# Gated S5, Mamba-2 and LRU branches followed by a sixteen-expert MoE

A Trainium2 kernel in Tile, and a series of changes to it. Each change is traced through the code, then its result is given.

The kernel normalises and modulates the input into split high and low parts `hxh` and `hxl`, and projects these with `proj`, which loads weights through `load_w` and runs `mm3` on the tensor engine into PSUM. Pool `p1` prepares the S5 branch and the convolutions, `p2` runs the chunked state-space branch in `states` and `chunk`, and `lru_tile` runs the recurrent branch with scans on the vector engine. Each call of `branch` multiplies one branch's output by its weights and a sigmoid gate; the first call starts the merge kept in `mgd`, and the other two add to it. Pools `p4` and `p5` then route tokens, run the experts with gathered rows and apply the final norm. Intermediate results pass through DRAM tiles of pool `dr`, and Tile orders all accesses by the dependencies it records and by slots per tag.

## The inputs

The reference program's inputs, by name, type and shape:

~~~text
x: float32 [1, 1024, 1024]
c: float32 [1, 1024]
ctx: float32 [1, 256, 1024]
c_ctx: float32 [1024]
w_mod: float32 [1, 1024, 6144]
b_mod: float32 [1, 6144]
norm1_g: float32 [1, 1024]
norm2_g: float32 [1, 1024]
w_in: float32 [1, 1024, 7200]
s5_lam_re: float32 [1, 2, 32, 64]
s5_lam_im: float32 [1, 2, 32, 64]
s5_log_step: float32 [1, 2, 32]
s5_b_re: float32 [1, 2, 32, 64, 16]
s5_b_im: float32 [1, 2, 32, 64, 16]
s5_c_re: float32 [1, 2, 32, 16, 64]
s5_c_im: float32 [1, 2, 32, 16, 64]
s5_d: float32 [1, 512]
s5_w_glu: float32 [1, 512, 2048]
m2_conv_w: float32 [1, 4, 1536]
m2_conv_b: float32 [1, 1536]
m2_dt_bias: float32 [1, 2, 16]
m2_a_log: float32 [1, 2, 16]
m2_d: float32 [1, 16]
m2_norm_g: float32 [1, 1024]
m2_w_out: float32 [1, 1024, 1024]
lru_conv_w: float32 [1, 4, 512]
lru_conv_b: float32 [1, 512]
lru_w_a: float32 [1, 2, 8, 64, 64]
lru_b_a: float32 [1, 2, 512]
lru_w_x: float32 [1, 2, 8, 64, 64]
lru_b_x: float32 [1, 2, 512]
lru_lam: float32 [1, 2, 512]
lru_w_out: float32 [1, 512, 1024]
w_o: float32 [1, 1024, 1024]
moe_w_router: float32 [1, 1024, 16]
moe_w1: float32 [1, 16, 1024, 1024]
moe_w3: float32 [1, 16, 1024, 1024]
moe_w2: float32 [1, 16, 1024, 1024]
final_norm_g: float32 [1024]
~~~

## The kernel

This version passes the check below. Parts that the changes do not touch are left out, as marked.

~~~python
import math
from contextlib import ExitStack
import concourse.bass as bass
import concourse.tile as tile
from concourse import mybir
from concourse._compat import with_exitstack
F32 = mybir.dt.float32
F32R = mybir.dt.float32r
U32 = mybir.dt.uint32
I32 = mybir.dt.int32
AF = mybir.ActivationFunctionType
ALU = mybir.AluOpType
AX = mybir.AxisListType
PSUM = bass.MemoryType.PSUM
DRAM = bass.MemoryType.DRAM
P = 128
D = 1024
KC = 8
S = 1024
SC = 256
ST = S + SC
EPS = 1e-6
WPRI = 1500
T5B = 7
ERAW = 26
S5B = {"Pm": 1, "Gt": 2, "co": 1, "si": 1, "rho": 1, "M": 2}
TWO_PI = 2.0 * math.pi
INV_2PI = 1.0 / TWO_PI
MAGIC = 1.5 * 2.0 ** 23
RC1 = 6.28125
RC2 = TWO_PI - RC1
OFF_U, OFF_Z, OFF_XBC, OFF_DT, OFF_XL, OFF_GL, OFF_G = 0, 512, 1536, 3072, 3104, 3616, 4128
def dap(t, off, dims):
    return bass.AP(tensor=t.tensor, offset=t.offset + off, ap=[list(d) for d in dims])
@with_exitstack
def backbone(ctx: ExitStack, tc: tile.TileContext, I, out, dbg=None, stop=None):
    nc = tc.nc
    V, A, G, T, Y = nc.vector, nc.scalar, nc.gpsimd, nc.tensor, nc.sync
    def emit(name, t, dt=F32):
        if dbg is None:
            return
        shape = tuple(t.shape)
        o = nc.dram_tensor("dbg_" + name, shape, dt, kind="ExternalOutput").ap()
        Y.dma_start(o, t)
        dbg.append("dbg_" + name)
    cp = ctx.enter_context(tc.tile_pool(name="const", bufs=1))
    dr = ctx.enter_context(tc.tile_pool(name="dram", bufs=1, space=DRAM))
    wstack = ctx.enter_context(ExitStack())
    wp = wstack.enter_context(tc.tile_pool(name="wp", bufs=2))
    psstack = ctx.enter_context(ExitStack())
    psp = psstack.enter_context(tc.tile_pool(name="psp", bufs=1, space=PSUM, reuse_waits="tile"))
    bankh = [lambda nm: psp.tile([P, 512], F32, tag="b", name=nm, bufs=5)]
    def bank(name):
        return bankh[0](name)
    def pbank(name):
        return psp.tile([P, 512], F32, tag="pp", name=name, bufs=3)
    ident = cp.tile([P, P], F32, name="ident")
    jp = cp.tile([P, P], F32, name="jp")
    G.iota(jp, pattern=[[1, P]], base=0, channel_multiplier=-1, allow_small_or_imprecise_dtypes=True)
    V.tensor_scalar(ident, jp, 0.0, None, op0=ALU.is_equal)
    mle = cp.tile([P, P], F32, name="mle")
    V.tensor_scalar(mle, jp, 0.0, None, op0=ALU.is_ge)
    mge = cp.tile([P, P], F32, name="mge")
    V.tensor_scalar(mge, jp, 0.0, None, op0=ALU.is_le)
    ones = cp.tile([P, P], F32, name="ones")
    V.memset(ones, 1.0)
    epsc = cp.tile([P, 1], F32, name="epsc")
    V.memset(epsc, EPS)
    hstack = ExitStack()
    hp = hstack.enter_context(tc.tile_pool(name="hp", bufs=1))
    hxh = hp.tile([P, KC, S], F32R, name="hxh")
    hxl = hp.tile([P, KC, S], F32R, name="hxl")
    cstack = ExitStack()
    hcp = cstack.enter_context(tc.tile_pool(name="hcp", bufs=1, reuse_waits="tile"))
    hch = hcp.tile([P, KC, SC], F32R, name="hch")
    hcl = hcp.tile([P, KC, SC], F32R, name="hcl")
    pcols = cp.tile([P, P], F32, name="pcols")
    ccols = cp.tile([P, 64], F32, name="ccols")
    with tc.tile_pool(name="pq", bufs=1, reuse_waits="tile") as pq:
        prow = pq.tile([P, P], F32, name="prow")
        PC = {}
# ... lines 82 to 88 left out
        crow = pq.tile([64, P], F32, name="crow")
# ... lines 90 to 95 left out
        V.tensor_copy(ccols, pb[:, P:P + 64])
    def pc(nm, k):
        return pcols[:, PC[nm] + k:PC[nm] + k + 1]
    with tc.tile_pool(name="p0", bufs=1, reuse_waits="tile") as p0:
        craw = p0.tile([P, KC, 2], F32, name="craw")
        Y.dma_start(craw[:, :, 0], dap(I["c"], 0, [[KC, P], [1, KC]]))
        Y.dma_start(craw[:, :, 1], dap(I["c_ctx"], 0, [[KC, P], [1, KC]]))
        scc = cp.tile([P, KC, 2], F32, name="scc")
        A.activation(scc, craw, AF.Silu)
        ss = p0.tile([P, 10], F32, name="ss")
        xhT = [p0.tile([P, ST], F32, name=f"xhT{k}") for k in range(KC)]
        xts = []
        for i in range(10):
            xt = p0.tile([P, D], F32, tag="xt", name=f"xt{i}", bufs=5)
# ... lines 110 to 112 left out
            jk = p0.tile([P, D], mybir.dt.bfloat16, tag="jk", name=f"jk{i}", bufs=1)
            A.activation(jk, xt, AF.Square, accum_out=ss[:, i:i + 1])
            v = p0.tile([P, 4], F32, tag="v", name=f"v{i}", bufs=3)
# ... lines 116 to 135 left out
        for j in range(KC):
            wm = p0.tile([P, 2048], F32, tag="wm", name=f"wm{j}", bufs=2)
# ... lines 138 to 140 left out
        mrow = p0.tile([2, 2048], F32, tag="wm", name="mrow", bufs=2)
# ... lines 142 to 148 left out
        modT = p0.tile([P, 16, 2], F32, name="modT")
        V.tensor_add(modT, pmt[:, 0:32].rearrange("p (k e) -> p k e", e=2),
                     pcols[:, PC["b_mod"]:PC["b_mod"] + 16][:, :, None].to_broadcast([P, 16, 2]))
        gs = p0.tile([P, 8, 2], F32, name="gs")
# ... lines 153 to 164 left out
    def load_w(src, ld, col, m, nk, nm):
        with tc.high_priority(offset=WPRI):
            raw = wp.tile([P, nk, m], F32, tag="raw", name="raw_" + nm, bufs=3)
            Y.dma_start(raw, dap(src, col, [[ld, P], [P * ld, nk], [1, m]]))
            hi = wp.tile([P, nk, m], F32R, tag="whi", name="whi_" + nm, bufs=2)
            lo = wp.tile([P, nk, m], F32R, tag="wlo", name="wlo_" + nm, bufs=2)
            A.copy(hi, raw)
            V.tensor_sub(lo, raw, hi.bitcast(F32))
        return hi, lo
    def mm3(ps, wh, wl, xh, xl, nk, first=True, last=True):
        for k in range(nk):
            T.matmul(ps, wh(k), xh(k), start=(first and k == 0), stop=False)
            T.matmul(ps, wh(k), xl(k), start=False, stop=False)
            T.matmul(ps, wl(k), xh(k), start=False, stop=(last and k == nk - 1))
    def proj(col, m, joint, nm, evac):
        hi, lo = load_w(I["w_in"], 7200, col, m, KC, nm)
        chunks = [(0, 512, hxh, hxl, 0), (512, 512, hxh, hxl, 512)]
        if joint:
            chunks.append((1024, 256, hch, hcl, 0))
        for (t0, n, xh, xl, s0) in chunks:
            ps = pbank(f"pj_{nm}_{t0}")
            mm3(ps[:m, :n], lambda k: hi[:, k, :], lambda k: lo[:, k, :], lambda k: xh[:, k, s0:s0 + n], lambda k: xl[:, k, s0:s0 + n], KC)
            with tc.high_priority(offset=WPRI):
                evac(ps, t0, n)
    s5_dram = dr.tile([4, P, S], F32, name="s5_dram")
    xcd = [dr.tile([P, 1283], F32, name=f"xcd{t}") for t in range(4)]
    gld = [dr.tile([P, S], F32, name=f"gld{t}") for t in range(4)]
    xbcd = [dr.tile([P, 2, S], F32, name=f"xbcd{t}") for t in range(4)]
    bcd = [dr.tile([P, 2, S], F32, name=f"bcd{t}") for t in range(4)]
    dt = cp.tile([P, 320], F32, name="dt")
    xed = dr.tile([10, P, 4, 512], F32, name="xed")
    btd = dr.tile([10, P, 256], F32, name="btd")
    szd = [dr.tile([P, 2, S], F32, name=f"szd{t}") for t in range(4)]
    dtb = cp.tile([32, 1], F32, name="dtb")
    Y.dma_start(dtb, dap(I["m2_dt_bias"], 0, [[1, 32], [1, 1]]))
    with tc.tile_pool(name="p1", bufs=1, reuse_waits="tile") as p1:
        NT = 19
        lam = p1.tile([P, 2, 32], F32, name="lam")
        pl = bank("pl")
        for e, nm in enumerate(("s5_lam_re", "s5_lam_im")):
            ln = p1.tile([32, 2, 64], F32, tag="ln", name=f"ln{e}", bufs=2)
# ... lines 206 to 208 left out
        step = p1.tile([P, 32], F32, name="step")
# ... lines 210 to 212 left out
        arai = p1.tile([P, 2, 32], F32, name="arai")
        V.tensor_mul(arai, lam, step[:, None, :].to_broadcast([P, 2, 32]))
        a8 = p1.tile([P, 2, 32], F32, name="a8")
        V.tensor_scalar(a8, arai, 8.0, None, op0=ALU.mult)
        nA = p1.tile([P, NT], F32, name="nA")
# ... lines 218 to 225 left out
        nJ = p1.tile([P, 160], F32, name="nJ")
# ... lines 227 to 230 left out
        pidx = p1.tile([64, 4], F32, name="pidx")
        G.iota(pidx[:, 0:1], pattern=[[1, 1]], base=0, channel_multiplier=1, allow_small_or_imprecise_dtypes=True)
        par = p1.tile([64, 2], F32, name="par")
# ... lines 234 to 238 left out
        eye16 = p1.tile([64, 16], F32, name="eye16")
        V.reduce_sum(eye16, ident[0:64, 0:64].rearrange("p (g o) -> p o g", o=16), axis=AX.X)
        d16 = p1.tile([64, 8], F32, name="d16")
        Y.dma_start(d16, dap(I["s5_d"], 0, [[1, 64], [64, 8]]))
        def sincos(ang, tmp, co, si):
            V.tensor_scalar(tmp, ang, INV_2PI, MAGIC, op0=ALU.mult, op1=ALU.add)
            V.tensor_scalar(tmp, tmp, MAGIC, None, op0=ALU.subtract)
            V.scalar_tensor_tensor(ang, tmp, -RC1, ang, op0=ALU.mult, op1=ALU.add)
            V.scalar_tensor_tensor(ang, tmp, -RC2, ang, op0=ALU.mult, op1=ALU.add)
            V.tensor_scalar(ang, ang, -math.pi, math.pi, op0=ALU.max, op1=ALU.min)
            A.activation(si, ang, AF.Sin)
            A.activation(tmp, ang, AF.Sin, scale=0.5)
            A.activation(tmp, tmp, AF.Square)
            V.tensor_scalar(co, tmp, -2.0, 1.0, op0=ALU.mult, op1=ALU.add)
        pw = p1.tile([P, 2, 32, NT], F32, name="pw")
        if True:
            shp = [P, 32, NT]
            q5 = lambda nm, n: p1.tile([P, 640], F32, tag="tt", name=nm, bufs=4)[:, 0:n]
            q4 = lambda nm, n: p1.tile([P, 512], F32, tag="td", name=nm, bufs=5)[:, 0:n]
# ... lines 258 to 283 left out
            cB = p1.tile([P, 3, 32, 16], F32, name="cB")
# ... lines 285 to 298 left out
            Cn = p1.tile([P, 2, 512], F32, name="Cn")
            for e, nm in enumerate(("s5_c_re", "s5_c_im")):
                cb_ = bank(f"cb{e}")
                for b in range(4):
                    ct_ = p1.tile([P, 2, 64], F32, tag="ln", name=f"cld{e}{b}", bufs=2)
# ... lines 304 to 307 left out
        ud = [dr.tile([P, 640], F32, name=f"ud{c}") for c in range(8)]
        yd = [dr.tile([P, 4, P], F32, name=f"yd{c}") for c in range(8)]
        def u_proj(ctile):
            u = p1.tile([P, 8, 160], F32, tag="ac", name=f"ush{ctile}", bufs=3)
            def ev(ps, t0, n):
                if t0 < S:
                    h = t0 // 512
                    A.copy(u[:, :, 32 + h:160:2], ps.rearrange("p (t w) -> p t w", w=64))
                else:
                    A.copy(u[:, :, 0:32], ps[:, :n].rearrange("p (c t) -> p t c", t=8))
            proj(OFF_U + ctile * P, P, True, f"u{ctile}", ev)
            for g in range(8):
                Y.dma_start(dap(ud[2 * ctile + g // 4], (g % 4) * 160 + 7 * 16 * 640, [[640, 16], [-16 * 640, 8], [1, 160]]), u[16 * g:16 * g + 16])
        rd = [dr.tile([64, 240], F32, name=f"rd{h}") for h in range(8)]
        st5 = {}
        def s5_tab(hb):
# ... lines 324 to 326 left out
            t5 = lambda nm, n=640: p1.tile([P, n], F32, tag="tt", name=f"{nm}{hb}", bufs=4)
# ... lines 328 to 330 left out
            co = p1.tile(sh3, F32, tag="co", name=f"co{hb}", bufs=S5B["co"])
            si = p1.tile(sh3, F32, tag="si", name=f"si{hb}", bufs=S5B["si"])
            V.tensor_mul(ang, a8[:, 1, gsl, None].to_broadcast(sh3), nJ[:, None, :].to_broadcast(sh3))
            sincos(ang, tmp, co, si)
            mc = p1.tile([P, 4, 32], F32, tag="mc", name=f"mc{hb}", bufs=1)
# ... lines 336 to 339 left out
            rho = p1.tile([P, 4, P], F32, tag="rho", name=f"rho{hb}", bufs=S5B["rho"])
            r8 = p1.tile([P, 4], F32, tag="r8", name=f"r8{hb}", bufs=2)
# ... lines 342 to 351 left out
            PT = [t5("pta"), t5("ptb")]
# ... lines 353 to 359 left out
            Pm = p1.tile([P, 2, 4, P], F32, tag="Pm", name=f"Pm{hb}", bufs=S5B["Pm"])
# ... lines 361 to 370 left out
            Gt = p1.tile([P, 2, 4, 144], F32, tag="Gt", name=f"Gt{hb}", bufs=S5B["Gt"])
# ... lines 372 to 389 left out
            rsb = p1.tile([64, 240], F32, tag="rsb", name=f"rsb{hb}", bufs=2)
# ... lines 391 to 399 left out
            M = p1.tile([P, 4, P], F32, tag="M", name=f"M{hb}", bufs=S5B["M"])
# ... lines 401 to 403 left out
        def s5_dat(hb):
            ctile, half = divmod(hb, 2)
            t5 = lambda nm, n=512: p1.tile([P, n], F32, tag="td", name=f"{nm}{hb}", bufs=5)
            co, si, rho, Pm, Gt, M = st5.pop(hb)
            U = p1.tile([P, 641], F32, tag="U", name=f"U{hb}", bufs=2)
# ... lines 409 to 414 left out
            fin = p1.tile([P, 2, 4], F32, tag="fin", name=f"fin{hb}", bufs=2)
            ta = p1.tile([P, 2, 4, 32], F32, tag="ta", name=f"ta{hb}", bufs=1)
# ... lines 417 to 434 left out
            W = [t5("wa"), t5("wb")]
# ... lines 436 to 461 left out
            ys = p1.tile([P, 4, P], F32, tag="td", name=f"ys{hb}", bufs=5)
            A.copy(ys, yp)
            Y.dma_start(yd[hb], ys)
            if half == 1:
                yl = p1.tile([P, 8, P], F32, tag="ac", name=f"yl{ctile}", bufs=3)
                for g in range(8):
                    Y.dma_start(yl[16 * g:16 * g + 16], dap(yd[2 * ctile + g // 4], (g % 4) * P, [[512, 16], [16 * 512, 8], [1, P]]))
                yn = p1.tile([P, S], F32, tag="ac", name=f"yn{ctile}", bufs=3)
                A.activation(yn.rearrange("p (h t w) -> p t w h", h=2, t=8), yl.rearrange("p t (w h) -> p t w h", h=2), AF.Gelu_apprx_tanh)
                Y.dma_start(s5_dram[ctile], yn)
        def conv_proj(col, wcol, bias, nm, func, dst, tok=None):
            xp = p1.tile([P, 1286], F32, tag="xp", name="xp_" + nm, bufs=2)
            G.memset(xp[:, 0:2], 0.0)
            G.memset(xp[:, 1026:1029], 0.0)
            G.memset(xp[:, 1285:1286], 0.0)
            def ev(ps, t0, n):
                o = 2 + t0 if t0 < S else 1029
                A.copy(xp[:, o:o + n], ps[:, :n])
            proj(col, P, True, nm, ev)
            ac = p1.tile([P, 1283], F32, tag="ac", name="ac_" + nm, bufs=3)
# ... lines 482 to 492 left out
            for (c0, n) in ((8, 2), (0, 4), (4, 4)):
# ... lines 494 to 497 left out
                ts_ = p1.tile([P, 512], F32, tag="td", name=f"ts_{nm}{c0}", bufs=5)
# ... lines 499 to 504 left out
        def xl_task(t):
            conv_proj(OFF_XL + t * P, lambda k: ccols[:, 48 + 4 * k + t:49 + 4 * k + t], pc("lcb", t), f"xl{t}", None, lambda ac: Y.dma_start(xcd[t], ac))
        def gl_task(t):
            def ev(ps, t0, n):
                gt = p1.tile([P, 512], F32, tag="td", name=f"gt{t}_{t0}", bufs=5)
                A.activation(gt, ps, AF.Gelu_apprx_tanh)
                Y.dma_start(gld[t][:, t0:t0 + n], gt)
            proj(OFF_GL + t * P, P, False, f"gl{t}", ev)
        def xb_store(t, ac):
            if t < 8:
                Y.dma_start(xbcd[t // 2][:, t % 2, :], ac[:, 0:S])
                return
            for gg in range(2):
                for cpy in range(2):
                    Y.dma_start(bcd[2 * (t % 2) + gg][64 * cpy:64 * cpy + 64, (t - 8) // 2, :], ac[64 * gg:64 * gg + 64, 0:S])
        def xb_task(t):
            conv_proj(OFF_XBC + t * P, lambda k: ccols[:, 12 * k + t:12 * k + t + 1], pc("m2cb", t), f"xb{t}", AF.Silu, lambda ac: xb_store(t, ac), t)
        def dt_task():
            dtT = p1.tile([32, ST], F32, tag="ac", name="dtT", bufs=3)
            def dt_ev(ps, t0, n):
                A.activation(dtT[:, t0:t0 + n], ps[:32, :n], AF.Identity, bias=dtb)
            proj(OFF_DT, 32, True, "dt", dt_ev)
            pd = bank("pd")
            for c in range(10):
                T.transpose(pd[:, c * 32:c * 32 + 32], dtT[:, c * P:(c + 1) * P], ident[:32, :32])
            V.tensor_copy(dt, pd[:, 0:320])
# ... lines 531 to 549 left out
    def softplus(x, n, pool, nm):
        t = [pool.tile([P, n], F32, tag=f"sp{q}", name=f"sp{q}_{nm}", bufs=1) for q in range(3)]
        A.activation(t[0], x, AF.Abs)
        A.activation(t[0], t[0], AF.Exp, scale=-1.0)
        V.tensor_scalar(t[1], t[0], 2.0, None, op0=ALU.add)
        V.reciprocal(t[1], t[1])
        V.tensor_mul(t[0], t[0], t[1])
        V.tensor_mul(t[1], t[0], t[0])
        V.tensor_scalar(t[2], t[1], 1.0 / 15.0, None, op0=ALU.mult)
        for q in (13, 11, 9, 7, 5, 3):
            V.scalar_tensor_tensor(t[2], t[2], 1.0 / q, t[1], op0=ALU.add, op1=ALU.mult)
        V.scalar_tensor_tensor(t[2], t[2], 1.0, t[0], op0=ALU.add, op1=ALU.mult)
        V.tensor_scalar(t[1], x, 0.0, None, op0=ALU.max)
        V.scalar_tensor_tensor(x, t[2], 2.0, t[1], op0=ALU.mult, op1=ALU.add)
    lru_dram = dr.tile([4, P, S], F32, name="lru_dram")
    modd = dr.tile([4, D], F32, name="modd")
    m2_dram = [dr.tile([P, 2, S], F32, name=f"m2_dram{g}") for g in range(4)]
    rowsd = dr.tile([4, 2, 4, S], F32, name="rowsd")
    rbd = dr.tile([1, S], F32, name="rbd")
    with tc.tile_pool(name="p2", bufs=1, reuse_waits="tile") as p2:
        n3 = [P, 10, 2, 16]
        softplus(dt, 320, p2, "d")
        dtv = dt.rearrange("p (c d h) -> p c d h", c=10, d=2)
        arow = p2.tile([P, 32], F32, name="arow")
        Y.dma_start(arow, dap(I["m2_a_log"], 0, [[0, P], [1, 32]]))
        A.activation(arow, arow, AF.Exp)
        la = p2.tile(n3, F32, name="la")
        V.scalar_tensor_tensor(la.rearrange("p c d h -> p c (d h)"), dt.rearrange("p (c e) -> p c e", c=10), -1.0,
                               arow[:, None, :].to_broadcast([P, 10, 32]), op0=ALU.mult, op1=ALU.mult)
        lf = la.rearrange("p c d h -> p (c d h)")
        pA = bank("pA")
        T.matmul(pA[:, 0:320], mle, lf, start=True, stop=True)
        pT = bank("pT")
        T.matmul(pT[:, 0:320], ones, lf, start=True, stop=True)
        pB = bank("pB")
        T.matmul(pB[:, 0:320], mge, lf, start=True, stop=True)
        XA = p2.tile(n3, F32, name="XA")
        for d, pp_ in ((0, pA), (1, pB)):
            V.tensor_copy(XA[:, :, d], pp_[:, 0:320].rearrange("p (c d h) -> p c d h", c=10, d=2)[:, :, d])
        At = p2.tile(n3, F32, name="At")
        V.tensor_copy(At.rearrange("p c d h -> p (c d h)"), pT[:, 0:320])
        dtd = p2.tile(n3, F32, name="dtd")
        V.tensor_sub(dtd, At, XA)
        V.tensor_scalar(dtd, dtd, 0.0, None, op0=ALU.min)
        A.activation(dtd, dtd, AF.Exp)
        V.tensor_mul(dtd, dtd, dtv)
        decS = p2.tile([P, 10, 16], F32, name="decS")
        A.activation(decS[0:64, 0:2], At[0:64, 8:10, 0], AF.Exp)
# ... lines 598 to 600 left out
        rw = p2.tile([32, S], F32, tag="Sn", name="rw", bufs=2)
# ... lines 602 to 608 left out
        Dc = p2.tile([P, 8], F32, name="Dc")
        for hh in range(2):
            Y.dma_start(Dc[64 * hh:64 * hh + 64, :], dap(I["m2_d"], hh, [[0, 64], [2, 8]]))
        ssum = p2.tile([P, S], F32, name="ssum")
        cf = lambda k: (8, 9)[k] if k < 2 else k - 2
        cb = lambda k: (9, 8)[k] if k < 2 else 9 - k
        def states():
            Sp = None
            v16 = lambda t: t.rearrange("p (h e) -> p h e", h=16)
            for k in range(9):
                st = [bank(f"st{k}_{q}") for q in range(2)]
                for d, c in ((0, cf(k)), (1, cb(k))):
                    xk = p2.tile([P, 1280], F32, tag="xk", name=f"xk{k}{d}", bufs=3)
                    Y.dma_start(xk[:, 0:D].rearrange("p (g e) -> p g e", g=4), xed[c][:, :, 0:256])
                    Y.dma_start(xk[:, D:D + 256], btd[c])
                    xd = p2.tile([P, D], F32, tag="xd", name=f"xd{k}{d}", bufs=2)
                    G.tensor_mul(v16(xd), v16(xk[:, 0:D]), dtd[:, c, d, :, None].to_broadcast([P, 16, 64]))
                    for g in range(4):
                        T.matmul(st[g // 2][64 * d:64 * d + 64, (g % 2) * 256:(g % 2 + 1) * 256],
                                 xk[:, D + 64 * g:D + 64 * g + 64], xd[:, 256 * g:256 * g + 256], start=True, stop=True)
                Sn = p2.tile([P, D], F32, tag="Sn", name=f"Sn{k}", bufs=2)
                if k > 0:
                    V.tensor_mul(v16(Sn), v16(Sp), decS[:, k, :, None].to_broadcast([P, 16, 64]))
                for q in range(2):
                    sl = slice(q * 512, (q + 1) * 512)
                    if k == 0:
                        V.tensor_copy(Sn[:, sl], st[q])
                    else:
                        V.tensor_add(Sn[:, sl], Sn[:, sl], st[q])
                if k > 0:
                    Y.dma_start(xed[cf(k + 1)][0:64, :, 256:512], Sn[0:64].rearrange("p (g e) -> p g e", g=4))
                    Y.dma_start(xed[cb(k + 1)][64:128, :, 256:512], Sn[64:128].rearrange("p (g e) -> p g e", g=4))
                Sp = Sn
        def z_task(t):
            def ev(ps, t0, n):
                zt = p2.tile([P, 512], F32, tag="zt", name=f"zt{t}{t0}", bufs=2)
                A.activation(zt, ps, AF.Silu)
                Y.dma_start(szd[t // 2][:, t % 2, t0:t0 + n], zt)
            proj(OFF_Z + t * P, P, False, f"z{t}", ev)
        yps = {}
        def chunk(g, c):
            q0 = c * P
            xe = p2.tile([P, 512], F32, tag="xe", name=f"xe{g}{c}", bufs=3)
            Y.dma_start(xe, xed[c][:, g, :])
            bc_ = p2.tile([P, 2, P], F32, tag="bc", name=f"bc{g}{c}", bufs=3)
            Y.dma_start(bc_, bcd[g][:, :, q0:q0 + P])
            Bc, Cd = bc_[0:64, 0, :], bc_[:, 1, :]
            rowb = p2.tile([P, 2, 4, P], F32, tag="rowb", name=f"rowb{g}{c}", bufs=3)
            Y.dma_start(rowb.rearrange("p d h q -> p (d h) q"), dap(rowsd, g * 8 * S + q0, [[0, P], [S, 8], [1, P]]))
            dec = p2.tile([P, 4, P], F32, tag="dec", name=f"dec{g}{c}", bufs=2)
            for d in range(2):
                A.activation(dec[64 * d:64 * d + 64], rowb[64 * d:64 * d + 64, d], AF.Exp)
            pcb = bank(f"pcb{g}{c}")
            T.matmul(pcb[:, 0:P], Bc, Cd[0:64, :], start=True, stop=True)
            CB = p2.tile([P, 2, P], F32, tag="CB", name=f"CB{g}{c}", bufs=2)
            V.tensor_mul(CB[:, 0], pcb[:, 0:P], mle)
            V.tensor_mul(CB[:, 1], pcb[:, 0:P], mge)
            for d in range(2):
                for h in range(4):
                    V.tensor_scalar(rowb[:, d, h], rowb[:, d, h], XA[:, c, d, 4 * g + h:4 * g + h + 1], 0.0, op0=ALU.subtract, op1=ALU.min)
            A.activation(rowb, rowb, AF.Exp)
            for d in range(2):
                for h in range(4):
                    V.scalar_tensor_tensor(rowb[:, d, h], rowb[:, d, h], dtv[:, c, d, 4 * g + h:4 * g + h + 1], CB[:, d], op0=ALU.mult, op1=ALU.mult)
            G.tensor_mul(dec, dec, Cd[:, None, :].to_broadcast([P, 4, P]))
            if c % 4 == 0:
                for t in range(2):
                    yps[t] = bank(f"yps{g}{c}{t}")
            for t in range(2):
                for hh in range(2):
                    h = 2 * t + hh
                    o_ = yps[t][64 * hh:64 * hh + 64, (c % 4) * P:(c % 4 + 1) * P]
                    xh_ = xe[:, h * 64:(h + 1) * 64]
                    T.matmul(o_, xh_, rowb[:, 0, h], start=True, stop=False)
                    T.matmul(o_, xh_, rowb[:, 1, h], start=False, stop=False)
                    T.matmul(o_, xe[:, 256 + h * 64:256 + (h + 1) * 64], dec[:, h], start=False, stop=True)
            if c % 4 == 3:
                cs = slice((c // 4) * 512, (c // 4 + 1) * 512)
                xq = p2.tile([P, 2, 512], F32, tag="xq", name=f"xq{g}{c}", bufs=1)
                Y.dma_start(xq, xbcd[g][:, :, cs])
                zq = p2.tile([P, 2, 512], F32, tag="zq", name=f"zq{g}{c}", bufs=1)
                Y.dma_start(zq, szd[g][:, :, cs])
                for t in range(2):
                    tt = 2 * g + t
                    V.scalar_tensor_tensor(xq[:, t], xq[:, t], Dc[:, tt:tt + 1], yps[t], op0=ALU.mult, op1=ALU.add)
                    V.tensor_mul(xq[:, t], xq[:, t], zq[:, t])
                    if tt == 0:
                        A.activation(ssum[:, cs], xq[:, t], AF.Square)
                    else:
                        A.activation(zq[:, t], xq[:, t], AF.Square)
                        G.tensor_add(ssum[:, cs], ssum[:, cs], zq[:, t])
                Y.dma_start(m2_dram[g][:, :, cs], xq)
        def mod_task(half):
            pm = bank(f"pm2_{half}")
            for j in range(KC):
                for q in range(2):
                    wm = p2.tile([P, 1024], F32, tag="wm2", name=f"wm{half}{j}{q}", bufs=2)
                    Y.dma_start(wm, dap(I["w_mod"], j * 6 * D + 2 * D + half * 2 * D + q * D, [[KC * 6 * D, P], [1, 1024]]))
                    for n in range(2):
                        r = 32 * (2 * q + n)
                        T.matmul(pm[r:r + 1, :], scc[:, j, 0:1], wm[:, n * 512:(n + 1) * 512], start=(j == 0), stop=(j == KC - 1))
            for n in range(4):
                mr = p2.tile([P, 512], F32, tag="mr", name=f"mr{half}{n}", bufs=1)
                r = slice(32 * n, 32 * n + 1)
                Y.dma_start(mr[r], dap(I["b_mod"], 2 * D + half * 2 * D + n * 512, [[1, 1], [1, 512]]))
                V.tensor_add(mr[r], mr[r], pm[r, :])
                Y.dma_start(dap(modd, half * 2 * D + n * 512, [[1, 1], [1, 512]]), mr[r])
        states()
        z_task(0)
        z_task(1)
        mod_task(0)
        for g in range(4):
            for c in range(8):
                chunk(g, c)
                if c in (1, 4) and g < 3:
                    z_task(2 * g + 2 + (c == 4))
            if g == 1:
                mod_task(1)
        rbc = p2.tile([P, S], F32, tag="xd", name="rbc", bufs=2)
        for h in range(2):
            pr_ = bank(f"rb{h}")
            T.matmul(pr_, ones, ssum[:, h * 512:(h + 1) * 512], start=True, stop=True)
            sl = rbc[:, h * 512:(h + 1) * 512]
            V.tensor_scalar(sl, pr_, 1.0 / D, EPS, op0=ALU.mult, op1=ALU.add)
        A.activation(rbc, rbc, AF.Sqrt)
        V.reciprocal(rbc, rbc)
        Y.dma_start(rbd, rbc[0:1, :])
    if dbg is not None:
        [emit(f"m2{g}", m2_dram[g]) for g in range(4)]; emit("rbc", rbd)
    if stop == "p2":
        hstack.close()
        return
    mgd = [dr.tile([KC, P, S], F32, name=f"mgd{i}") for i in range(2)]
    mstack = ExitStack()
    def load_y(pool, src, n, scale=None):
        hi, lo = [], []
        for k in range(n):
            raw = pool.tile([P, S], F32, tag="mg", name="yraw", bufs=2)
            Y.dma_start(raw, src[k])
            if scale is not None:
                V.tensor_scalar(raw, raw, scale(k), None, op0=ALU.mult)
            a = pool.tile([P, S], F32R, name=f"yhi{k}")
            b = pool.tile([P, S], F32R, name=f"ylo{k}")
            A.copy(a, raw)
            V.tensor_sub(b, raw, a.bitcast(F32))
            hi.append(a)
            lo.append(b)
        return hi, lo
    def sigm(pool, ps, nm):
        t = pool.tile([P, 512], F32, tag="sg", name=nm, bufs=3)
        A.activation(t, ps, AF.Sigmoid)
        return t
    def branch(pool, src, n, w, wcols, gate, nm, prev, done, scale=None, rbc=None, hook=None):
        hi, lo = load_y(pool, src, n, scale)
        for d in range(KC):
            if hook is not None:
                hook(d)
            ws = [load_w(w, wcols, c0 + d * P, P, n, f"{nm}{d}_{c0}") for c0 in range(0, wcols, D)]
            gw = load_w(I["w_in"], 7200, OFF_G + gate * D + d * P, P, KC, f"{nm}g{d}")
            mg = pool.tile([P, S], F32, tag="mg", name=f"mg{nm}{d}", bufs=2)
            if prev is not None:
                Y.dma_start(mg, prev[d])
            for h in range(2):
                sl = slice(h * 512, (h + 1) * 512)
                po = []
                for q, (wh, wl) in enumerate(ws):
                    ps = bank(f"bo{nm}{d}{h}{q}")
                    mm3(ps, lambda k: wh[:, k, :], lambda k: wl[:, k, :], lambda k: hi[k][:, sl], lambda k: lo[k][:, sl], n)
                    po.append(ps)
                pg = pbank(f"bg{nm}{d}{h}")
                mm3(pg, lambda k: gw[0][:, k, :], lambda k: gw[1][:, k, :], lambda k: hxh[:, k, sl], lambda k: hxl[:, k, sl], KC)
                with tc.high_priority(offset=WPRI):
                    sg = sigm(pool, pg, "sgg")
                    if len(po) == 2:
                        s2 = sigm(pool, po[1], "sgl")
                        V.tensor_mul(s2, s2, po[0])
                        V.tensor_mul(mg[:, sl], s2, sg)
                    else:
                        if rbc is not None:
                            G.tensor_mul(sg, sg, rbc[:, sl])
                        V.tensor_mul(sg, sg, po[0])
                        V.tensor_add(mg[:, sl], mg[:, sl], sg)
            done(d, mg)
    with tc.tile_pool(name="p3a", bufs=1, reuse_waits="tile") as p3a:
        lsp = p3a.tile([P, 8], F32, name="lsp")
        V.tensor_scalar(lsp, pcols[:, PC["llam"]:PC["llam"] + 8], -1.0, None, op0=ALU.mult)
        softplus(lsp, 8, p3a, "l")
        lsc = p3a.tile([P, 2, 8], F32, name="lsc")
        V.tensor_scalar(lsc[:, 0], lsp, -8.0, None, op0=ALU.mult)
        V.tensor_scalar(lsc[:, 1], lsp, 8.0, None, op0=ALU.mult)
        SQE = math.sqrt(EPS)
        def lru_tile(t):
            lt = lambda nm, b=1: p3a.tile([P, 1283], F32, tag=nm, name=f"{nm}{t}", bufs=b)
            xc = lt("lxc")
            Y.dma_start(xc, xcd[t])
            lw = p3a.tile([P, 2, 2, P], F32, tag="lw", name=f"lw{t}", bufs=1)
            G.memset(lw, 0.0)
            for e, nm in enumerate(("lru_w_a", "lru_w_x")):
                for hh in range(2):
                    Y.dma_start(lw[64 * hh:64 * hh + 64, e, :, 64 * hh:64 * hh + 64],
                                dap(I[nm], (2 * t + hh) * 4096, [[64, 64], [8 * 4096, 2], [1, 64]]))
            hs = None
            for d in range(2):
                r, ig = lt("lr"), lt("li")
                G.memset(r[:, 1024:1027], 0.0)
                G.memset(ig[:, 1024:1027], 0.0)
                for e, (dst, bn) in enumerate(((r, "lba"), (ig, "lbx"))):
                    for (t0, n) in ((0, 512), (512, 512), (1027, 256)):
                        ps = bank(f"lps{t}{d}{e}{t0}")
                        T.matmul(ps[:, :n], lw[:, e, d, :], xc[:, t0:t0 + n], start=True, stop=True)
                        A.activation(dst[:, t0:t0 + n], ps[:, :n], AF.Sigmoid, bias=pc(bn, 4 * d + t))
                a, q = lt("la"), lt("lq")
                A.activation(a, r, AF.Exp, scale=lsc[:, 0, 4 * d + t:4 * d + t + 1])
                A.activation(r, r, AF.Tanh, scale=lsc[:, 1, 4 * d + t:4 * d + t + 1])
                V.tensor_mul(q, a, a)
                V.scalar_tensor_tensor(q, q, 1.0, r, op0=ALU.add, op1=ALU.mult)
                A.activation(q, q, AF.Sqrt)
                V.tensor_mul(ig, ig, xc)
                V.scalar_tensor_tensor(ig, q, SQE, ig, op0=ALU.max, op1=ALU.mult)
                if d == 0:
                    V.tensor_tensor_scan(q[:, 1027:1283], a[:, 1027:1283], ig[:, 1027:1283], 0.0, op0=ALU.mult, op1=ALU.add)
                    hs = p3a.tile([P, S], F32, tag="lh", name=f"lh{t}", bufs=1)
                    V.tensor_tensor_scan(hs, a[:, 0:S], ig[:, 0:S], q[:, 1282:1283], op0=ALU.mult, op1=ALU.add)
                else:
                    V.tensor_tensor_scan(q[:, 1027:1283][:, ::-1], a[:, 1027:1283][:, ::-1], ig[:, 1027:1283][:, ::-1], 0.0, op0=ALU.mult, op1=ALU.add)
                    V.tensor_tensor_scan(q[:, 0:S][:, ::-1], a[:, 0:S][:, ::-1], ig[:, 0:S][:, ::-1], q[:, 1027:1028], op0=ALU.mult, op1=ALU.add)
                    V.tensor_add(hs, hs, q[:, 0:S])
                    gl = a[:, 0:S]
                    Y.dma_start(gl, gld[t])
                    V.tensor_mul(hs, hs, gl)
                    Y.dma_start(lru_dram[t], hs)
        branch(p3a, s5_dram, 4, I["s5_w_glu"], 2 * D, 0, "s", None, lambda d, mg: Y.dma_start(mgd[0][d], mg),
               hook=lambda d: lru_tile(d // 2) if d % 2 == 0 else None)
    if dbg is not None:
        emit("lru", lru_dram)
    with tc.tile_pool(name="p3b", bufs=1, reuse_waits="tile") as p3b:
        rbc = p3b.tile([P, S], F32, name="rbc3")
        Y.dma_start(rbc, dap(rbd, 0, [[0, P], [1, S]]))
        branch(p3b, [m2_dram[k // 2][:, k % 2, :] for k in range(8)], 8, I["m2_w_out"], D, 1, "m", mgd[0], lambda d, mg: Y.dma_start(mgd[1][d], mg), scale=lambda k: pc("m2g", k), rbc=rbc)
    mp = tc.alloc_tile_pool(name="mp", bufs=1, reuse_waits="tile", side="right")
    ms = []
    def mdone(d, mg):
        a = mp.tile([P, S], F32R, name=f"mhi{d}")
        b = mp.tile([P, S], F32R, name=f"mlo{d}")
        A.copy(a, mg)
        V.tensor_sub(b, mg, a.bitcast(F32))
        ms.append((a, b))
        if dbg is not None:
            emit(f"merged{d}", mg)
    with tc.tile_pool(name="p3c", bufs=1, reuse_waits="tile") as p3c:
        branch(p3c, lru_dram, 4, I["lru_w_out"], D, 2, "l", mgd[1], mdone)
    hstack.close()
    wstack.close()
    accd = dr.tile([S, D], F32, name="accd")
    h2d = dr.tile([S, D], F32, name="h2d")
    rp = ctx.enter_context(tc.tile_pool(name="rp", bufs=1, reuse_waits="tile"))
    affT = rp.tile([16, S], F32, name="affT")
    def rstd_of(ssq, v):
        V.tensor_scalar(v[:, 0:1], ssq, 1.0 / D, EPS, op0=ALU.mult, op1=ALU.add)
        A.activation(v[:, 1:2], v[:, 0:1], AF.Sqrt)
        V.reciprocal(v[:, 2:3], v[:, 1:2])
        V.tensor_mul(v[:, 3:4], v[:, 2:3], v[:, 2:3])
        V.tensor_mul(v[:, 3:4], v[:, 3:4], v[:, 0:1])
        V.tensor_scalar(v[:, 3:4], v[:, 3:4], -0.5, 1.5, op0=ALU.mult, op1=ALU.add)
        V.tensor_mul(v[:, 2:3], v[:, 2:3], v[:, 3:4])
        return v[:, 2:3]
    with tc.tile_pool(name="p4", bufs=1, reuse_waits="tile") as p4:
        def split4(src, nm):
            raw = p4.tile([P, D], F32, tag="raw4", name="r_" + nm, bufs=3)
            Y.dma_start(raw, src)
            a = p4.tile([P, D], F32R, tag="hl4", name="h_" + nm, bufs=16)
            b = p4.tile([P, D], F32R, tag="hl4", name="l_" + nm, bufs=16)
            A.copy(a, raw)
            V.tensor_sub(b, raw, a.bitcast(F32))
            return a, b
# ... lines 884 to 887 left out
        for nm, r in (("m2", 0), ("m3", 1), ("m4", 2)):
            t = p4.tile([P, D], F32, name="bc_" + nm)
            Y.dma_start(t, dap(modd, r * D, [[0, P], [1, D]]))
            bc[nm] = t
        g2 = p4.tile([P, D], F32, tag="raw4", name="g2", bufs=3)
        Y.dma_start(g2, dap(I["norm2_g"], 0, [[0, P], [1, D]]))
        V.scalar_tensor_tensor(bc["m4"], bc["m4"], 1.0, g2, op0=ALU.add, op1=ALU.mult)
        wr = p4.tile([P, KC, 16], F32, name="wr")
        Y.dma_start(wr, dap(I["moe_w_router"], 0, [[16, P], [16 * P, KC], [1, 16]]))
        for i in range(8):
            xr = p4.tile([P, D], F32, tag="xr", name=f"xr{i}", bufs=2)
            xi = p4.tile([P, D], F32, tag="raw4", name=f"xi{i}", bufs=3)
# ... lines 900 to 909 left out
            v = p4.tile([P, 5], F32, tag="v4", name=f"v4{i}", bufs=2)
            h2 = p4.tile([P, D], F32, tag="h2", name=f"h2{i}", bufs=2)
# ... lines 912 to 916 left out
            h2T = p4.tile([P, D], F32, tag="h2T", name=f"h2T{i}", bufs=1)
# ... lines 918 to 926 left out
            sm = p4.tile([P, 20], F32, tag="sm", name=f"sm{i}", bufs=2)
# ... lines 928 to 937 left out
    wts = rp.tile([16, P], F32, name="wts")
    idu = rp.tile([16, P], U32, name="idu")
    idf = rp.tile([16, P], F32, name="idf")
    idx = rp.tile([P, 16], I32, name="idx")
    wtT = rp.tile([P, 16], F32, name="wtT")
# ... lines 943 to 957 left out
    with tc.tile_pool(name="p5", bufs=1, reuse_waits="tile") as p5:
        m5 = p5.tile([P, D], F32, name="m5")
        Y.dma_start(m5, dap(modd, 3 * D, [[0, P], [1, D]]))
        fg = p5.tile([P, D], F32, name="fg")
        Y.dma_start(fg, dap(I["final_norm_g"], 0, [[0, P], [1, D]]))
        def wload(src, e, j, nm):
            raw = p5.tile([P, D], F32, tag="eraw", name=f"er_{nm}{e}_{j}", bufs=ERAW)
            Y.dma_start(raw, dap(src, e * D * D + j * D, [[KC * D, P], [1, D]]))
            a = p5.tile([P, D], F32R, tag="ehi", name=f"eh_{nm}{e}_{j}", bufs=4)
            b = p5.tile([P, D], F32R, tag="elo", name=f"el_{nm}{e}_{j}", bufs=4)
            A.copy(a, raw)
            (G if j % 4 == 3 else V).tensor_sub(b, raw, a.bitcast(F32))
            return a, b
        def tsplit(src, nm):
            a = p5.tile([P, KC, P], F32R, tag="thi", name="th_" + nm, bufs=2)
            b = p5.tile([P, KC, P], F32R, tag="tlo", name="tl_" + nm, bufs=2)
            sv = src.rearrange("s (p j) -> s j p", j=KC)
            for n in range(2):
                tb = bank(f"tb_{nm}{n}")
                for q in range(4):
                    T.transpose(tb[:, q * P:(q + 1) * P], sv[:, 4 * n + q, :], ident)
                tv = tb.rearrange("p (q s) -> p q s", q=4)
                A.copy(a[:, 4 * n:4 * n + 4], tv)
                V.tensor_sub(b[:, 4 * n:4 * n + 4], tv, a[:, 4 * n:4 * n + 4].bitcast(F32))
            return a, b
        def mm_e(pss, X, src, e, nm):
            for j in range(KC):
                a, b = wload(src, e, j, nm)
                for n in range(2):
                    sl = slice(n * 512, (n + 1) * 512)
                    T.matmul(pss[n], X[0][:, j, :], a[:, sl], start=(j == 0), stop=False)
                    T.matmul(pss[n], X[1][:, j, :], a[:, sl], start=False, stop=False)
                    T.matmul(pss[n], X[0][:, j, :], b[:, sl], start=False, stop=(j == KC - 1))
        def stage_a(e):
            xs = p5.tile([P, D], F32, tag="xs", name=f"xs{e}", bufs=2)
            G.indirect_dma_start(out=xs, out_offset=None, in_=h2d[:, :],
                                 in_offset=bass.IndirectOffsetOnAxis(ap=idx[:, e:e + 1], axis=0))
            X = tsplit(xs, f"x{e}")
            h1 = [psp5.tile([P, 512], F32, tag="h1", name=f"h1_{e}{n}", bufs=2) for n in range(2)]
            mm_e(h1, X, I["moe_w1"], e, "w1")
            h3 = [psp5.tile([P, 512], F32, tag="h3", name=f"h3_{e}{n}", bufs=2) for n in range(2)]
            mm_e(h3, X, I["moe_w3"], e, "w3")
            hid = p5.tile([P, D], F32, tag="hid", name=f"hid{e}", bufs=2)
# ... lines 1001 to 1005 left out
        def stage_b(e, hid):
            X = tsplit(hid, f"h{e}")
            py = [psp5.tile([P, 512], F32, tag="py", name=f"py_{e}{n}", bufs=2) for n in range(2)]
            mm_e(py, X, I["moe_w2"], e, "w2")
            ys = p5.tile([P, D], F32, tag="ysm", name=f"ysm{e}", bufs=2)
            for n in range(2):
                sl = slice(n * 512, (n + 1) * 512)
                V.scalar_tensor_tensor(ys[:, sl], py[n], wtT[:, e:e + 1], m5[:, sl], op0=ALU.mult, op1=ALU.mult)
            G.indirect_dma_start(out=accd[:, :], out_offset=bass.IndirectOffsetOnAxis(ap=idx[:, e:e + 1], axis=0),
                                 in_=ys, in_offset=None, compute_op=ALU.add)
        psstack.close()
        psp5 = tc.alloc_tile_pool(name="psp5", bufs=1, space=PSUM, reuse_waits="tile")
        bankh[0] = lambda nm: psp5.tile([P, 512], F32, tag="tb", name=nm, bufs=2)
# ... lines 1019 to 1026 left out
        for i in range(8):
            t = p5.tile([P, D], F32, tag="eraw", name=f"fx{i}", bufs=ERAW)
            Y.dma_start(t, accd[i * P:(i + 1) * P, :])
            o = p5.tile([P, D], F32, tag="xs", name=f"fo{i}", bufs=2)
            v = p5.tile([P, 5], F32, tag="v5", name=f"v5{i}", bufs=4)
# ... lines 1032 to 1035 left out
_INS = ['x', 'c', 'ctx', 'c_ctx', 'w_mod', 'b_mod', 'norm1_g', 'norm2_g', 'w_in', 's5_lam_re', 's5_lam_im', 's5_log_step', 's5_b_re', 's5_b_im', 's5_c_re', 's5_c_im', 's5_d', 's5_w_glu', 'm2_conv_w', 'm2_conv_b', 'm2_dt_bias', 'm2_a_log', 'm2_d', 'm2_norm_g', 'm2_w_out', 'lru_conv_w', 'lru_conv_b', 'lru_w_a', 'lru_b_a', 'lru_w_x', 'lru_b_x', 'lru_lam', 'lru_w_out', 'w_o', 'moe_w_router', 'moe_w1', 'moe_w3', 'moe_w2', 'final_norm_g']
def build(inputs, dbg=None, stop=None):
    import numpy as np
    import concourse.bacc as bacc
    nc = bacc.Bacc("TRN2", target_bir_lowering=False, num_devices=1)
    arrays, I = {}, {}
    for name in _INS:
        a = np.ascontiguousarray(inputs[name])
        arrays[f"in_{name}_dram"] = a
        I[name] = nc.dram_tensor(f"in_{name}_dram", a.shape, mybir.dt.from_np(a.dtype), kind="ExternalInput").ap()
    out = nc.dram_tensor("out_0_dram", (1, S, D), F32, kind="ExternalOutput").ap()
    with tile.TileContext(nc) as tc:
        backbone(tc, I, out, dbg=dbg, stop=stop)
    return nc, arrays
def kernel(**inputs):
    from concourse.bass_utils import run_bass_kernel_spmd
    nc, arrays = build(inputs)
    r = run_bass_kernel_spmd(nc, [arrays], core_ids=[0])
    return r.results[0]["out_0_dram"]
~~~

## The check

Each version is built for the chip and then run in the instruction-level simulator with its race detector on. The run must end, and the outputs must be finite and agree with the reference within bounds. A version can fail by a data race (a PSUM bank conflict among them), a semaphore race, a deadlock, NaN or inf, wrong values, a read of memory that it has not written, or a refusal by the build. The simulator fills memory that was never written with NaN and refuses most reads of bytes that still belong to an earlier tile. Tile gives a tile its slot at its first write; tiles of one tag take their slots in the order in which the code first writes them, while other ready work may be reordered; a deadlock over slots is found when the kernel is built.

## Change 1, to the kernel above

~~~diff
--- before.py
+++ after.py
@@ -1044,7 +1044,7 @@
         arrays[f"in_{name}_dram"] = a
         I[name] = nc.dram_tensor(f"in_{name}_dram", a.shape, mybir.dt.from_np(a.dtype), kind="ExternalInput").ap()
     out = nc.dram_tensor("out_0_dram", (1, S, D), F32, kind="ExternalOutput").ap()
-    with tile.TileContext(nc) as tc:
+    with tile.TileContext(nc, schedule_with_timeline_sim=True) as tc:
         backbone(tc, I, out, dbg=dbg, stop=stop)
     return nc, arrays
 def kernel(**inputs):
~~~

The change passes `schedule_with_timeline_sim=True` to `tile.TileContext` and leaves the kernel body as it was. Two things are to be checked: whether tiles sharing a tag, such as `raw`, `whi` and `wlo` in `load_w`, can all obtain slots in the order the scheduler then picks, and whether every read of a DRAM buffer such as `xed` or `rowsd` stays ordered after its writes.

Tiles of one tag are first written in code order, so a free slot can go only to that tag's next tile, and picking one ready instruction takes no slot from another. The flag sits outside `backbone`, where the `bufs` counts and data edges are fixed, and the version it starts from builds without a deadlock. The tightest printed place for these tags is the "s" call of `branch`: three `load_w` calls per `d` against `bufs=2` for `whi` and `wlo`. `gw` waits for `ws[0]`, last read by the `mm3` at `h` = 1. That group needs the iteration's third `b` bank of five, and nothing that `gw` feeds. No circle exists in any order. `raw`, with 3 slots, is freed by `A.copy` and `V.tensor_sub`.

`xed` and `rowsd` come from `dr.tile`. `states` writes `xed[...][..., 256:512]` halves, and `chunk` reads `xed[c][:, g, :]`; `dap` keeps `tensor=t.tensor`, so reads of `rowsd` resolve to their buffer. Tile records each read against earlier writes and generates the semaphore wait. The Trainium skill, "DMA: Bandwidth & Descriptors", states that the full completion increment means the data has landed.

Verdict: it passes the check.

Result: the version passed the check.

## Change 2, on top of change 1

This one passes the check and is taken as given; a later change starts from it.

~~~diff
--- before.py
+++ after.py
@@ -641,7 +641,7 @@
                 Sp = Sn
         def z_task(t):
             def ev(ps, t0, n):
-                zt = p2.tile([P, 512], F32, tag="zt", name=f"zt{t}{t0}", bufs=2)
+                zt = p2.tile([P, 512], F32, tag="zt", name=f"zt{t}{t0}", bufs=3)
                 A.activation(zt, ps, AF.Silu)
                 Y.dma_start(szd[t // 2][:, t % 2, t0:t0 + n], zt)
             proj(OFF_Z + t * P, P, False, f"z{t}", ev)
~~~

## Change 3, to the kernel above

This one passes the check and is taken as given; a later change starts from it.

~~~diff
--- before.py
+++ after.py
@@ -23,6 +23,8 @@
 WPRI = 1500
 T5B = 7
 ERAW = 26
+LHI, LLO = 80.0, -300.0
+FMIN = 1.2e-38
 S5B = {"Pm": 1, "Gt": 2, "co": 1, "si": 1, "rho": 1, "M": 2}
 TWO_PI = 2.0 * math.pi
 INV_2PI = 1.0 / TWO_PI
~~~

## Change 4, on top of change 2

~~~diff
--- before.py
+++ after.py
@@ -23,6 +23,8 @@
 WPRI = 1500
 T5B = 7
 ERAW = 26
+LHI, LLO = 80.0, -300.0
+FMIN = 1.2e-38
 S5B = {"Pm": 1, "Gt": 2, "co": 1, "si": 1, "rho": 1, "M": 2}
 TWO_PI = 2.0 * math.pi
 INV_2PI = 1.0 / TWO_PI
@@ -566,6 +568,7 @@
     m2_dram = [dr.tile([P, 2, S], F32, name=f"m2_dram{g}") for g in range(4)]
     rowsd = dr.tile([4, 2, 4, S], F32, name="rowsd")
     rbd = dr.tile([1, S], F32, name="rbd")
+    gmd = [dr.tile([P, S], F32, name=f"gmd{d}") for d in range(KC)]
     with tc.tile_pool(name="p2", bufs=1, reuse_waits="tile") as p2:
         n3 = [P, 10, 2, 16]
         softplus(dt, 320, p2, "d")
@@ -586,6 +589,14 @@
         XA = p2.tile(n3, F32, name="XA")
         for d, pp_ in ((0, pA), (1, pB)):
             V.tensor_copy(XA[:, :, d], pp_[:, 0:320].rearrange("p (c d h) -> p c d h", c=10, d=2)[:, :, d])
+        XL = p2.tile(n3, F32, name="XL")
+        xlf = XL.rearrange("p c d h -> p (c d h)")
+        V.tensor_scalar(xlf, dt, FMIN, None, op0=ALU.max)
+        A.activation(xlf, xlf, AF.Ln)
+        V.tensor_sub(XL, XA, XL)
+        lim = p2.tile([P, 2, P], F32, name="lim")
+        for d, m in enumerate((mle, mge)):
+            V.tensor_scalar(lim[:, d], m, LHI - LLO, LLO, op0=ALU.mult, op1=ALU.add)
         At = p2.tile(n3, F32, name="At")
         V.tensor_copy(At.rearrange("p c d h -> p (c d h)"), pT[:, 0:320])
         dtd = p2.tile(n3, F32, name="dtd")
@@ -645,6 +656,12 @@
                 A.activation(zt, ps, AF.Silu)
                 Y.dma_start(szd[t // 2][:, t % 2, t0:t0 + n], zt)
             proj(OFF_Z + t * P, P, False, f"z{t}", ev)
+        def gate_task(d):
+            def ev(ps, t0, n):
+                zt = p2.tile([P, 512], F32, tag="zt", name=f"gz{d}{t0}", bufs=3)
+                A.activation(zt, ps, AF.Sigmoid)
+                Y.dma_start(gmd[d][:, t0:t0 + n], zt)
+            proj(OFF_G + D + d * P, P, False, f"gm{d}", ev)
         yps = {}
         def chunk(g, c):
             q0 = c * P
@@ -660,16 +677,12 @@
                 A.activation(dec[64 * d:64 * d + 64], rowb[64 * d:64 * d + 64, d], AF.Exp)
             pcb = bank(f"pcb{g}{c}")
             T.matmul(pcb[:, 0:P], Bc, Cd[0:64, :], start=True, stop=True)
-            CB = p2.tile([P, 2, P], F32, tag="CB", name=f"CB{g}{c}", bufs=2)
-            V.tensor_mul(CB[:, 0], pcb[:, 0:P], mle)
-            V.tensor_mul(CB[:, 1], pcb[:, 0:P], mge)
             for d in range(2):
                 for h in range(4):
-                    V.tensor_scalar(rowb[:, d, h], rowb[:, d, h], XA[:, c, d, 4 * g + h:4 * g + h + 1], 0.0, op0=ALU.subtract, op1=ALU.min)
+                    V.scalar_tensor_tensor(rowb[:, d, h], rowb[:, d, h], XL[:, c, d, 4 * g + h:4 * g + h + 1], lim[:, d], op0=ALU.subtract, op1=ALU.min)
             A.activation(rowb, rowb, AF.Exp)
-            for d in range(2):
-                for h in range(4):
-                    V.scalar_tensor_tensor(rowb[:, d, h], rowb[:, d, h], dtv[:, c, d, 4 * g + h:4 * g + h + 1], CB[:, d], op0=ALU.mult, op1=ALU.mult)
+            G.tensor_add(rowb[:, 0], rowb[:, 0], rowb[:, 1])
+            V.tensor_mul(rowb[:, 0], rowb[:, 0], pcb[:, None, 0:P].to_broadcast([P, 4, P]))
             G.tensor_mul(dec, dec, Cd[:, None, :].to_broadcast([P, 4, P]))
             if c % 4 == 0:
                 for t in range(2):
@@ -680,7 +693,6 @@
                     o_ = yps[t][64 * hh:64 * hh + 64, (c % 4) * P:(c % 4 + 1) * P]
                     xh_ = xe[:, h * 64:(h + 1) * 64]
                     T.matmul(o_, xh_, rowb[:, 0, h], start=True, stop=False)
-                    T.matmul(o_, xh_, rowb[:, 1, h], start=False, stop=False)
                     T.matmul(o_, xe[:, 256 + h * 64:256 + (h + 1) * 64], dec[:, h], start=False, stop=True)
             if c % 4 == 3:
                 cs = slice((c // 4) * 512, (c // 4 + 1) * 512)
@@ -698,32 +710,18 @@
                         A.activation(zq[:, t], xq[:, t], AF.Square)
                         G.tensor_add(ssum[:, cs], ssum[:, cs], zq[:, t])
                 Y.dma_start(m2_dram[g][:, :, cs], xq)
-        def mod_task(half):
-            pm = bank(f"pm2_{half}")
-            for j in range(KC):
-                for q in range(2):
-                    wm = p2.tile([P, 1024], F32, tag="wm2", name=f"wm{half}{j}{q}", bufs=2)
-                    Y.dma_start(wm, dap(I["w_mod"], j * 6 * D + 2 * D + half * 2 * D + q * D, [[KC * 6 * D, P], [1, 1024]]))
-                    for n in range(2):
-                        r = 32 * (2 * q + n)
-                        T.matmul(pm[r:r + 1, :], scc[:, j, 0:1], wm[:, n * 512:(n + 1) * 512], start=(j == 0), stop=(j == KC - 1))
-            for n in range(4):
-                mr = p2.tile([P, 512], F32, tag="mr", name=f"mr{half}{n}", bufs=1)
-                r = slice(32 * n, 32 * n + 1)
-                Y.dma_start(mr[r], dap(I["b_mod"], 2 * D + half * 2 * D + n * 512, [[1, 1], [1, 512]]))
-                V.tensor_add(mr[r], mr[r], pm[r, :])
-                Y.dma_start(dap(modd, half * 2 * D + n * 512, [[1, 1], [1, 512]]), mr[r])
         states()
         z_task(0)
         z_task(1)
-        mod_task(0)
+        fill = []
+        for g in range(3):
+            fill += [lambda t=2 * g + 2: z_task(t), lambda d=2 * g: gate_task(d), lambda t=2 * g + 3: z_task(t), lambda d=2 * g + 1: gate_task(d)]
+        fill += [lambda: gate_task(6), lambda: gate_task(7)]
         for g in range(4):
             for c in range(8):
                 chunk(g, c)
-                if c in (1, 4) and g < 3:
-                    z_task(2 * g + 2 + (c == 4))
-            if g == 1:
-                mod_task(1)
+                if c % 2 == 0 and fill:
+                    fill.pop(0)()
         rbc = p2.tile([P, S], F32, tag="xd", name="rbc", bufs=2)
         for h in range(2):
             pr_ = bank(f"rb{h}")
@@ -758,13 +756,17 @@
         t = pool.tile([P, 512], F32, tag="sg", name=nm, bufs=3)
         A.activation(t, ps, AF.Sigmoid)
         return t
-    def branch(pool, src, n, w, wcols, gate, nm, prev, done, scale=None, rbc=None, hook=None):
+    def branch(pool, src, n, w, wcols, gate, nm, prev, done, scale=None, rbc=None, hook=None, gsrc=None):
         hi, lo = load_y(pool, src, n, scale)
         for d in range(KC):
             if hook is not None:
                 hook(d)
             ws = [load_w(w, wcols, c0 + d * P, P, n, f"{nm}{d}_{c0}") for c0 in range(0, wcols, D)]
-            gw = load_w(I["w_in"], 7200, OFF_G + gate * D + d * P, P, KC, f"{nm}g{d}")
+            if gsrc is None:
+                gw = load_w(I["w_in"], 7200, OFF_G + gate * D + d * P, P, KC, f"{nm}g{d}")
+            else:
+                gt = pool.tile([P, S], F32, tag="gt", name=f"gt{nm}{d}", bufs=2)
+                Y.dma_start(gt, gsrc[d])
             mg = pool.tile([P, S], F32, tag="mg", name=f"mg{nm}{d}", bufs=2)
             if prev is not None:
                 Y.dma_start(mg, prev[d])
~~~

The change folds `dt` and the masks into the exponent through `XL` and `lim`, merges `rowb`'s directions, replaces `mod_task` with `gate_task` calls writing `gmd`, and adds `gsrc` to `branch`. Two things are to be checked: whether the summed `rowb[:, 0]` times `pcb` equals the former masked, `dt`-weighted terms, and whether `modd` is written before `p4` and `p5` read it.

`XL` is `XA` minus the logarithm of `dt` clamped at `FMIN`, so `rowb` minus `XL` is the former difference plus ln `dt`, and `AF.Exp` yields the `dt` factor. `lim` is 80 where the mask is 1 and -300 where it is 0; exp(-300) is 0 in fp32, so the minimum applies the mask. `G.tensor_add` sums both directions, and one product with `pcb` gives what two matmuls on `xh_` accumulated. This place holds.

`modd` is a [4, D] DRAM tile. `mod_task(0)` wrote rows 0 and 1, and `mod_task(1)` rows 2 and 3. The diff deletes the function and both calls, and the only DRAM tile that `gate_task` writes is `gmd`. The loop in `p4` still loads `dap(modd, r * D, ...)` for rows 0 to 2, and `p5` loads row 3 into `m5`.

The `p4` loop is met first. Tile has no write to order it after, the simulator's memory there is NaN, and the load spreads row 0 over all 128 partitions. On a chip these rows would hold nothing that this kernel wrote. `gmd` has no reader, since no call passes `gsrc`.

Verdict: it produces NaN or inf.

Result: the version produced NaN or inf.

~~~text
NonfiniteError: modd_4596 has 131072 nan elements, 100%
~~~

## Change 5, on top of change 3

~~~diff
--- before.py
+++ after.py
@@ -1046,7 +1046,7 @@
         arrays[f"in_{name}_dram"] = a
         I[name] = nc.dram_tensor(f"in_{name}_dram", a.shape, mybir.dt.from_np(a.dtype), kind="ExternalInput").ap()
     out = nc.dram_tensor("out_0_dram", (1, S, D), F32, kind="ExternalOutput").ap()
-    with tile.TileContext(nc) as tc:
+    with tile.TileContext(nc, schedule_with_timeline_sim=True) as tc:
         backbone(tc, I, out, dbg=dbg, stop=stop)
     return nc, arrays
 def kernel(**inputs):
~~~

The change passes `schedule_with_timeline_sim=True` to `tile.TileContext`, on a version that also defines `LHI`, `LLO` and `FMIN`. Two things are to be checked: whether the PSUM tiles of tags `b` and `pp` are released in time for later ones under the order the scheduler picks, and whether slots of `raw`, `whi` and `wlo` are reused only after their last readers.

`psp` holds 5 banks of tag `b` and 3 of tag `pp`. In `chunk`, two `yps` banks stay live over four chunks, leaving three for `pcb`, each freed by the two `V.tensor_mul` into `CB`. In the "s" call of `branch` four `bo` banks are live per `d`, and two `pg` banks of `pp`. They are freed by `sigm` and `V.tensor_mul(s2, s2, po[0])`. In each `h` the first tile of tag `sg` is written from `pg`, so in tag order these need `pg` and so `gw`. `gw` needs a `whi` slot from `ws[0]`, whose last `mm3` at `h` = 1 writes the third `b` bank of that `d`. Banks of the preceding `d` wait on weights, `sg` and `mg` tiles earlier in tag order, and the `lps` banks of `lru_tile` on that function's own tiles. No chain of these waits returns to its start, so every order of ready work finishes.

`raw` is read by `A.copy` and `V.tensor_sub`; `whi` by that subtraction and two matmuls per `k`; `wlo` by the third. A release depends on all accessors, and the next tile's first write waits on it: the load for `raw`, the copy for `whi`, the subtraction for `wlo`. These edges come from the accesses in `backbone`, which the flag does not touch. `LHI`, `LLO` and `FMIN` enter no instruction.

Verdict: it passes the check.

Result: the version passed the check.
